# A change to a kernel

A Trainium2 kernel in Tile for eight cores. Each change is traced through the code before it is run; then its result is given, and at the end why.

## The inputs

From the reference program:

~~~python
D_MODEL = 1024
BATCH = 1
SEQ = 2048
DEPTH = 1
GLA_HEADS = 4
GLA_DK = 64
GLA_DV = 128
GLA_KEY_W = GLA_HEADS * GLA_DK
GLA_VAL_W = GLA_HEADS * GLA_DV
GLA_GATE_RANK = 16
GLA_GATE_NORMALIZER = 16.0
GLA_CHUNK = 64
POOL_GROUPS = 4
POOL_WINDOWS = (2, 4, 8, 16)
POOL_W = D_MODEL // 2
POOL_GW = POOL_W // POOL_GROUPS
IN_WIDTHS = (GLA_KEY_W, GLA_KEY_W, GLA_VAL_W, GLA_VAL_W, GLA_GATE_RANK, POOL_W, D_MODEL, D_MODEL)
D_IN = sum(IN_WIDTHS)
N_GROUPS = 4
EXPERTS_PER_GROUP = 8
N_EXPERTS = N_GROUPS * EXPERTS_PER_GROUP
TOP_K_IN_GROUP = 2
D_EXPERT = 256
MOE_BLOCK = 128
NORM_EPS = 1e-6
kernel_name = "hybrid_gla_pool_hmoe_block"
_drawn_inputs = setup_float32
def setup_float32(seed: int = 0) -> dict:
    key = jax.random.key(0)
    ks = jax.random.split(key, 24)
    L, D = DEPTH, D_MODEL
    nrm = lambda k, shape, s: jax.random.normal(k, shape, jnp.float32) * s
    return {
        "x": nrm(ks[0], (BATCH, SEQ, D), 1.0),
        "norm1_g": 1.0 + nrm(ks[1], (L, D), 0.05),
        "w_in": nrm(ks[2], (L, D, D_IN), D ** -0.5),
        "w_alpha_up": nrm(ks[3], (L, GLA_GATE_RANK, GLA_KEY_W), GLA_GATE_RANK ** -0.5),
        "b_alpha": nrm(ks[4], (L, GLA_KEY_W), 0.1),
        "gla_norm_g": 1.0 + nrm(ks[5], (L, GLA_VAL_W), 0.05),
        "w_gla_branch": nrm(ks[6], (L, GLA_VAL_W, D), GLA_VAL_W ** -0.5),
        "pool_w": nrm(ks[7], (L, POOL_GROUPS, POOL_GW, POOL_GW), POOL_GW ** -0.5),
        "pool_scale": 1.0 + nrm(ks[8], (L, POOL_W), 0.05),
        "w_pool_branch": nrm(ks[9], (L, POOL_W, D), POOL_W ** -0.5),
        "w_out": nrm(ks[10], (L, D, D), D ** -0.5),
        "norm2_g": 1.0 + nrm(ks[11], (L, D), 0.05),
        "w_router_group": nrm(ks[12], (L, D, N_GROUPS), D ** -0.5),
        "b_router_group": nrm(ks[13], (L, N_GROUPS), 0.01),
        "w_router_expert": nrm(ks[14], (L, N_GROUPS, D, EXPERTS_PER_GROUP), D ** -0.5),
        "b_router_expert": nrm(ks[15], (L, N_GROUPS, EXPERTS_PER_GROUP), 0.01),
        "w_exp_gate": nrm(ks[16], (L, N_EXPERTS, D, D_EXPERT), D ** -0.5),
        "w_exp_up": nrm(ks[17], (L, N_EXPERTS, D, D_EXPERT), D ** -0.5),
        "w_exp_down": nrm(ks[18], (L, N_EXPERTS, D_EXPERT, D), D_EXPERT ** -0.5),
        "norm_f_g": 1.0 + nrm(ks[19], (D,), 0.05),
    }
def setup_float32(seed=0):
    import zlib
    import numpy as np
    out = dict(_drawn_inputs(seed))
    spreads = {}
    factors = {'b_router_group': 6.509, 'b_router_expert': 4.598}
    for name, (base, spread) in spreads.items():
        noise = np.random.default_rng([zlib.crc32(name.encode()), seed]).standard_normal(out[name].shape)
        drawn = base * np.exp(spread * noise) if base else spread * noise
        out[name] = __import__('jax').numpy.asarray(drawn.astype(out[name].dtype))
    for name, factor in factors.items():
        out[name] = (out[name] * factor).astype(out[name].dtype)
    return out
def setup_inputs():
    return {k: jnp.asarray(v).astype(jnp.bfloat16) for k, v in setup_float32(0).items()}
~~~

## The kernel

This version passes the check below. Parts that the changes do not touch are left out, as marked.

~~~python
import numpy as np
import ml_dtypes
import concourse.bass as bass
from concourse import mybir
from concourse.libnrt import PhysicalAddress, get_dma_mask_from_physical, logical_to_physical_core_id
BF = mybir.dt.bfloat16
F32 = mybir.dt.float32
U32 = mybir.dt.uint32
ACT = mybir.ActivationFunctionType
ALU = mybir.AluOpType
AX = mybir.AxisListType
T = 256
HALO = 16
D = 1024
EPS = 1e-6
CAP = 32
HC, AT = 16, 10
SLOTS, TS = 2 * HC, 2 * AT
GROUPS = [list(range(8))]
AXES = ("core_a", "core_b", "hbm")
CQ, CK, CV, CR, CA, CU, CGG, CGP = 0, 256, 512, 1024, 1536, 1552, 2064, 3088
LNEXP, EXPTANH, SILU = "natural_log_exp_and_others", "exp_and_others", "silu_and_others"
def input_shard_spec():
    return {
        "x": (None, AXES, None),
    }
def _const_table():
    p = np.arange(128)
    ident = np.eye(128)
    causal = ((p[:, None] // 64) == (p[None, :] // 64)) & (p[:, None] <= p[None, :])
    tri = p[:, None] < p[None, :]
    ones = np.ones((128, 128))
    row = lambda a: np.broadcast_to(a.reshape(1, -1), (128, a.size))
    t = np.concatenate([ident, causal, tri, ones, ones / 128.0, row(np.arange(1, 33)), row(np.arange(32)),
                        row(np.arange(32) // 8), row(2 * np.arange(AT)[None] + np.arange(2)[:, None] + 1),
                        row(TS - 2 * np.arange(AT)[None] - np.arange(2)[:, None])], axis=1)
    return np.ascontiguousarray(t.astype(ml_dtypes.bfloat16))
C_ID, C_CAUSAL, C_TRI, C_ONES, C_MEAN, C_IOTA1, C_IOTA0, C_GIOTA, C_SLOT, C_END = 0, 128, 256, 384, 512, 640, 672, 704, 736, 736 + 2 * TS
def _core_table():
    rows = []
    for pid in range(8):
# ... lines 42 to 46 left out
        add = np.where(np.arange(8) < pid, 0.0, -1e30)
        sel = (np.arange(8) == pid - 1) * 1.0
        corr = np.ones((4, 16))
        if pid == 0:
            for g, w in enumerate((2, 4, 8, 16)):
# ... lines 52 to 55 left out
K_M, K_ADD, K_SEL, K_CORR, K_END = 0, 64, 72, 80, 144
V_G1, V_BAL, V_GNG, V_PSC, V_G2, V_END = 0, 8, 10, 14, 18, 26
V_SPLIT = 10
class _Pinned:
    def __init__(self, tc, eng):
        self._tc, self._eng = tc, eng
    def __getattr__(self, name):
        f = getattr(self._eng, name)
        return lambda *a, **k: self._tc.keep_in_program_order(f(*a, **k))
def kernel(tc, ins, outs):
    nc = tc.nc
    v, g, sy = nc.vector, nc.gpsimd, nc.sync
    s, pe, gp = _Pinned(tc, nc.scalar), _Pinned(tc, nc.tensor), _Pinned(tc, nc.gpsimd)
    vp = _Pinned(tc, v)
    out = outs[0]
# ... lines 71 to 73 left out
    with ExitStack() as st:
        P = st.enter_context(tc.sbuf_pool(name="persist", bufs=1))
        BIG = st.enter_context(tc.sbuf_pool(name="big", bufs=1))
        PS = st.enter_context(tc.tile_pool(name="ps", bufs=8, space=bass.MemoryType.PSUM))
        def ps(dtype=F32, n=512):
            return PS.tile([128, n], dtype, name="ps", tag="ps")
        w_in = BIG.tile([128, 8, 4112], BF, name="w_in", offset=0)
        OB = 65792
        wgla = BIG.tile([128, 4, 1024], BF, name="wgla", offset=OB)
        wpool = BIG.tile([128, 4, 1024], BF, name="wpool", offset=OB + 8192)
        wout = BIG.tile([128, 8, 1024], BF, name="wout", offset=OB + 16384)
        cbf = P.tile([128, C_END], BF, name="cbf")
        kst = P.tile([128, K_END], F32, name="kst")
        xt = P.tile([128, 2, D], BF, name="xt")
        gfb = P.tile([128, D], BF, name="gfb")
        g2b = P.tile([128, D], BF, name="g2b")
        vrow = P.tile([V_SPLIT, 128], BF, name="vrow")
        vrow2 = P.tile([V_END - V_SPLIT, 128], BF, name="vrow2")
        vec = P.tile([128, V_END], F32, name="vec")
        wal = P.tile([16, 256], BF, name="wal")
        plw = P.tile([128, 4, 128], BF, name="plw")
        wrb = P.tile([128, 8, 36], BF, name="wrb")
        brb = P.tile([128, 36], BF, name="brb")
        mT = P.tile([128, 8, T], BF, name="mT")
        PA_cm = tc.sbuf_pool(name="pa", bufs=1)
        PA = PA_cm.__enter__()
        hT = PA.tile([128, 8, T], BF, name="hT")
        sg = PA.tile([128, 8, T], BF, name="sg")
        sp = PA.tile([128, 8, T], BF, name="sp")
        srecv = PA.tile([128, 8, 322], F32, name="srecv")
        win = ins["w_in"][0].rearrange("(k p) c -> p k c", p=128)
        x3d = ins["x"][0].rearrange("(i p) d -> i p d", p=128)
        def vload(q, tile_, nm, o, n):
            q.dma_start(out=tile_[o:o + n, :], in_=ins[nm][0].rearrange("(k p) -> k p", p=128))
# ... lines 108 to 126 left out
        def late_loads(after):
            first = sy.dma_start(out=plw[:], in_=ins["pool_w"][0].rearrange("g c d -> c g d"))
            tc.add_manual_dep(first.ins, after.ins.name, mybir.DependencyInfo(mybir.DependencyClass.Sync, mybir.DependencyReason.DATA),
                              reason="exchange first")
            sy.dma_start(out=wpool[:], in_=ins["w_pool_branch"][0].rearrange("(k p) c -> p k c", p=128))
            sy.dma_start(out=wgla[:], in_=ins["w_gla_branch"][0].rearrange("(k p) c -> p k c", p=128))
            sy.dma_start(out=wout[:], in_=ins["w_out"][0].rearrange("(k p) c -> p k c", p=128))
            for gi in range(4):
                sy.dma_start(out=wrb[:, :, 8 * gi:8 * gi + 8],
                             in_=ins["w_router_expert"][0, gi].rearrange("(k p) e -> p k e", p=128))
            sy.dma_start(out=wrb[:, :, 32:36], in_=ins["w_router_group"][0].rearrange("(k p) e -> p k e", p=128))
            sy.dma_start(out=brb[:, 0:32],
                         in_=ins["b_router_expert"][0].rearrange("(o g) e -> o (g e)", o=1).broadcast_to([128, 32]))
            sy.dma_start(out=brb[:, 32:36], in_=ins["b_router_group"][0:1, :].broadcast_to([128, 4]))
            sy.dma_start(out=g2b[:], in_=ins["norm2_g"][0:1, :].broadcast_to([128, D]))
            sy.dma_start(out=gfb[:], in_=ins["norm_f_g"].rearrange("(o d) -> o d", o=1).broadcast_to([128, D]))
        ident = cbf[:, C_ID:C_ID + 128]
        causal = cbf[:, C_CAUSAL:C_CAUSAL + 128]
        tri = cbf[:, C_TRI:C_TRI + 128]
        ones = cbf[:, C_ONES:C_ONES + 128]
        mean = cbf[:, C_MEAN:C_MEAN + 128]
        iota1 = cbf[:, C_IOTA1:C_IOTA1 + 32]
# ... lines 149 to 152 left out
        epsb = P.tile([128, 1], F32, name="epsb")
        reset = PA.tile([128, T], F32, name="reset")
# ... lines 155 to 157 left out
        qpad = PA.tile([128, 2, 2, T], BF, name="qpad")
        kpad = PA.tile([128, 4, 256], BF, name="kpad")
        g.memset(qpad[64:128, :, 0, :], 0.0)
        g.memset(qpad[0:64, :, 1, :], 0.0)
        g.memset(kpad[:], 0.0)
        def rstd_from(dst, ss, n):
            s.activation(dst, ss, ACT.Ln, scale=1.0 / n, bias=epsb[:dst.shape[0]])
            s.activation(dst, dst, ACT.Exp, scale=-0.5)
        wsrc = P.tile([128, 128], BF, name="wsrc")
        v.memset(wsrc[:], 1.0)
        def keep_warm(n):
            pw = ps()
            for _ in range(n):
                pe.matmul(pw[:].rearrange("p (r f) -> p r f", r=4), lhsT=wsrc[:],
                          rhs=wsrc[:].unsqueeze(1).broadcast_to([128, 4, 128]), start=True, stop=True)
        keep_warm(9)
        s.preload_act_table_set(LNEXP)
        h0 = PA.tile([128, 2, D], BF, name="h0", tag="h0")
        junk = PA.tile([128, 2, D], BF, name="junk", tag="junk")
        ss1 = PA.tile([128, 2, 2], F32, name="ss1")
        rs1 = PA.tile([128, 2], F32, name="rs1")
# ... lines 179 to 184 left out
        pvec = ps(BF, 1024)
        pe.transpose(pvec[:, 0:V_SPLIT], vrow[:], ident[:V_SPLIT, :V_SPLIT])
        vp.tensor_tensor(rs1[:, 1:2], ss1[:, 1, 0:1], ss1[:, 1, 1:2], op=ALU.add)
        for i in range(2):
# ... lines 189 to 192 left out
        for i in range(2):
            keep_warm(2)
            for q in range(4):
                pt = ps(BF, 1024)
                for k in range(2):
                    pe.transpose(pt[:, k * 128:(k + 1) * 128], h0[:, i, (2 * q + k) * 128:(2 * q + k + 1) * 128], ident)
                cols = slice(i * 128, (i + 1) * 128)
                if (i, q) in ((0, 1), (0, 3), (1, 1)):
                    for k in range(2):
                        s.activation(hT[:, 2 * q + k, cols], pt[:, k * 128:(k + 1) * 128], ACT.Copy, scale=vc(V_G1 + 2 * q + k))
                else:
                    vp.tensor_tensor(hT[:, 2 * q:2 * q + 2, cols], pt[:, 0:256].rearrange("p (k t) -> p k t", k=2),
                                     vec[:, V_G1 + 2 * q:V_G1 + 2 * q + 2].unsqueeze(2).broadcast_to([128, 2, 128]), op=ALU.mult)
        def proj(dst, col, m=128):
            for k in range(8):
                pe.matmul(dst, lhsT=w_in[:, k, col:col + m], rhs=hT[:, k, :], start=k == 0, stop=k == 7)
        pal = ps()
        proj(pal[:16, 0:T], CA, m=16)
        alow = PA.tile([16, T], BF, name="alow")
# ... lines 212 to 215 left out
        for hp in range(2):
            pe.matmul(pz[:, hp * T:(hp + 1) * T], lhsT=wal[:, hp * 128:(hp + 1) * 128], rhs=alow[:], start=True, stop=True)
        proj(pk[:, T:2 * T], CK + 128)
        za = PA.tile([128, 2, T], F32, name="za", tag="f2k", bufs=5)
        zm = PA.tile([128, 2, T], F32, name="zm", tag="f2k", bufs=5)
        for hp in range(2):
# ... lines 222 to 226 left out
        bc = PA.tile([128, 2, T], F32, name="bc", tag="f2k", bufs=5)
        for hp in range(2):
            v.tensor_tensor_scan(bc[:, hp, :], reset[:], zm[:, hp, :], 0.0, op0=ALU.mult, op1=ALU.add)
        eb = PA.tile([128, 2, T], F32, name="eb", tag="f2k", bufs=5)
        enb = PA.tile([128, 2, T], F32, name="enb", tag="f2k", bufs=5)
        s.activation(enb[:], bc[:], ACT.Exp, scale=-1.0 / 16)
        s.activation(eb[:], bc[:], ACT.Exp, scale=1.0 / 16)
        dec = PA.tile([128, 2, 4], F32, name="dec")
        v.tensor_copy(dec[:], eb[:, :, 63::64])
        kdec = PA.tile([128, 2, T], BF, name="kdec")
        kend = PA.tile([128, 2, T], BF, name="kend")
        pq = ps()
        for hp in range(2):
            proj(pq[:, hp * T:(hp + 1) * T], CQ + hp * 128)
        v.tensor_tensor(kdec[:], pk[:].rearrange("p (h t) -> p h t", h=2), enb[:], op=ALU.mult)
        for hp in range(2):
            v.tensor_tensor(kend[:, hp, :].rearrange("p (n t) -> p n t", n=4),
                            kdec[:, hp, :].rearrange("p (n t) -> p n t", n=4),
                            dec[:, hp, :].unsqueeze(2).broadcast_to([128, 4, 64]), op=ALU.mult)
        pq3 = pq[:].rearrange("p (h t) -> p h t", h=2)
        vt = PA.tile([128, 2, 512], BF, name="vt")
        for i in range(2):
# ... lines 249 to 252 left out
        N = HALO + T
        uu = PA.tile([128, 4, N], F32, name="uu")
        for a in range(2):
            pu = ps()
            for b in range(2):
                proj(pu[:, b * T:(b + 1) * T], CU + (2 * a + b) * 128)
            s.copy(uu[:, 2 * a:2 * a + 2, HALO:], pu[:].rearrange("p (b t) -> p b t", b=2))
        pvec = ps(BF, 1024)
        nv = V_END - V_SPLIT
        pe.transpose(pvec[:, 0:nv], vrow2[:], ident[:nv, :nv])
        s.copy(vec[:, V_SPLIT:], pvec[:, 0:nv])
        for i in range(2):
            pt = ps(BF, 1024)
            for hp in range(2):
                pe.transpose(pt[:, hp * 128:(hp + 1) * 128], kend[:, hp, i * 128:(i + 1) * 128], ident)
            s.copy(kpad[0:64, 2 * i, :], pt[0:64, 0:256])
            v.tensor_copy(kpad[64:128, 2 * i + 1, :], pt[64:128, 0:256])
        inc = PA.tile([128, 4, 2, 128], F32, name="inc")
        for n in range(4):
            pi = ps()
            for hp in range(2):
                pe.matmul(pi[:, hp * 256:(hp + 1) * 256], lhsT=kpad[:, n, hp * 128:(hp + 1) * 128],
                          rhs=vt[:, n // 2, hp * 256:(hp + 1) * 256], start=True, stop=True)
            pi3 = pi[:].rearrange("p (h x) -> p h x", h=2)
            s.copy(inc[0:64, n], pi3[0:64, :, 0:128])
            v.tensor_copy(inc[64:128, n], pi3[64:128, :, 128:256])
        spay = PA.tile([128, 322], F32, name="spay")
        t2 = PA.tile([128, 2, 128], F32, name="t2")
        t3 = PA.tile([128, 2, 128], F32, name="t3")
        g.tensor_copy(spay[:, 258:322].rearrange("p (a t) -> p a t", a=4), uu[:, :, T:N])
        v.tensor_reduce(spay[:, 256:258], bc[:, :, 63::64], axis=AX.X, op=ALU.add)
        for hp in range(2):
            v.scalar_tensor_tensor(t2[:, hp], inc[:, 0, hp], dec[:, hp, 1:2], inc[:, 1, hp], op0=ALU.mult, op1=ALU.add)
            v.scalar_tensor_tensor(t3[:, hp], t2[:, hp], dec[:, hp, 2:3], inc[:, 2, hp], op0=ALU.mult, op1=ALU.add)
            last = v.scalar_tensor_tensor(spay[:, hp * 128:(hp + 1) * 128], t3[:, hp], dec[:, hp, 3:4], inc[:, 3, hp],
                                          op0=ALU.mult, op1=ALU.add)
        with tc.collective(replica_groups=GROUPS, shared_outs=[srecv[:]], sems=1) as cc:
            n_ = cc.remote_dma_broadcast_einops(srecv[:], spay[:], remote_sem=cc.sems[0], repeat="R p f -> S p R f")
            cc.wait_inc(cc.sems[0], n_, acquire=[srecv[:]])
        late_loads(last)
        for c in range(2):
            a, b = 64 * c, 64 * c + 64
            v.scalar_tensor_tensor(qpad[a:b, :, c, :], pq3[a:b], 0.125, eb[a:b], op0=ALU.mult, op1=ALU.mult)
        dcum = PA.tile([128, 2, 4], F32, name="dcum")
        v.tensor_tensor(dcum[:, :, 2:3], dec[:, :, 0:1], dec[:, :, 1:2], op=ALU.mult)
        v.tensor_tensor(dcum[:, :, 3:4], dcum[:, :, 2:3], dec[:, :, 2:3], op=ALU.mult)
        scT = PA.tile([128, 2, 2, 2, 128], BF, name="scT")
        for i in range(2):
            for hp in range(2):
                psx = ps()
                pe.matmul(psx[:, 0:256].rearrange("p (c t) -> p c t", c=2), lhsT=kdec[:, hp, i * 128:(i + 1) * 128],
                          rhs=qpad[:, hp, :, i * 128:(i + 1) * 128], start=True, stop=True)
                v.tensor_tensor(scT[:, i, hp], psx[:, 0:256].rearrange("p (c t) -> p c t", c=2),
                                causal.unsqueeze(1).broadcast_to([128, 2, 128]), op=ALU.mult)
        s.preload_act_table_set(EXPTANH)
        rr = PA.tile([128, 4, T], BF, name="rr")
        th = PA.tile([128, 4, T], F32, name="th", tag="th")
        for a in range(2):
            pr = ps()
            for b in range(2):
                proj(pr[:, b * T:(b + 1) * T], CR + (2 * a + b) * 128)
            pr3 = pr[:].rearrange("p (b t) -> p b t", b=2)
            s.activation(th[:, 2 * a:2 * a + 2], pr3, ACT.Tanh, scale=0.5)
            v.scalar_tensor_tensor(rr[:, 2 * a:2 * a + 2], th[:, 2 * a:2 * a + 2], 1.0, pr3, op0=ALU.add, op1=ALU.mult)
        def gate(col, dst, a):
            pg = ps()
            for b in range(2):
                proj(pg[:, b * T:(b + 1) * T], col + (2 * a + b) * 128)
            s.activation(dst[:, 2 * a:2 * a + 2], pg[:].rearrange("p (b t) -> p b t", b=2), ACT.Tanh, scale=0.5)
        gate(CGG, sg, 0)
        gate(CGG, sg, 1)
        hsel = PA.tile([128, 8, 64], F32, name="hsel", tag="f2k", bufs=5)
# ... lines 325 to 329 left out
        sA = PA.tile([128, 4, N], F32, name="sA")
        g.tensor_tensor(sA[:, :, 1:N], uu[:, :, 1:N], uu[:, :, 0:N - 1], op=ALU.add)
        lw3 = PA.tile([128, 2, 8, 8], F32, name="lw3")
        lw = PA.tile([128, 2, 8], F32, name="lw")
        for hp in range(2):
# ... lines 335 to 339 left out
        S0 = PA.tile([128, 2, 128], F32, name="S0")
        Sb = PA.tile([128, 4, 2, 128], BF, name="Sb")
        for c in range(7):
            for hp in range(2):
                f = slice(hp * 128, hp * 128 + 128)
                if c == 0:
                    vp.tensor_scalar(S0[:, hp], srecv[:, 0, f], lw[:, hp, 0:1], None, op0=ALU.mult)
                else:
                    vp.scalar_tensor_tensor(S0[:, hp], srecv[:, c, f], lw[:, hp, c:c + 1], S0[:, hp], op0=ALU.mult, op1=ALU.add)
        for hp in range(2):
# ... lines 350 to 357 left out
        sB = PA.tile([128, 3, N], F32, name="sB")
        dT = PA.tile([128, 4, T], BF, name="dT")
        def window(gi, src, w):
            g.tensor_tensor(src[:, HALO:2 * HALO], src[:, HALO:2 * HALO], kst[:, K_CORR + 16 * gi:K_CORR + 16 * gi + 16], op=ALU.mult)
            vp.scalar_tensor_tensor(dT[:, gi], src[:, HALO:N], 1.0 / w, uu[:, gi, HALO:N], op0=ALU.mult, op1=ALU.subtract)
# ... lines 363 to 365 left out
        oT = PA.tile([128, 4, T], BF, name="oT")
        o2 = PA.tile([128, 4, T], BF, name="o2", tag="junk")
        on = PA.tile([128, 4, T], F32, name="on", tag="th")
        ro = PA.tile([128, 4, T], F32, name="ro", tag="h0")
        pms = []
        for hp in range(2):
            po = ps()
            po3 = po[:].rearrange("p (c t) -> p c t", c=2)
            first = True
            for i in range(2):
                for c in range(2):
                    h = 2 * hp + c
                    pe.matmul(po3[:, c, i * 128:(i + 1) * 128], lhsT=vt[:, i, h * 128:(h + 1) * 128],
                              rhs=scT[:, i, hp, c, :], start=first, stop=False, skip_group_check=True)
                    first = False
            for n in range(4):
                pe.matmul(po3[:, :, n * 64:(n + 1) * 64], lhsT=Sb[:, n, hp], rhs=qpad[:, hp, :, n * 64:(n + 1) * 64],
                          start=False, stop=n == 3, skip_group_check=True)
            hs = slice(2 * hp, 2 * hp + 2)
            s.activation(o2[:, hs], po3, ACT.Square)
            for c in range(2):
# ... lines 387 to 391 left out
        mix = PA.tile([128, 4, T], BF, name="mix")
        gate(CGP, sp, 2)
        gate(CGP, sp, 3)
        for a in range(2):
            pm = ps()
            for b in range(2):
                gi = 2 * a + b
                pe.matmul(pm[:, b * T:(b + 1) * T], lhsT=plw[:, gi, :], rhs=dT[:, gi, :], start=True, stop=True)
            v.tensor_tensor(mix[:, 2 * a:2 * a + 2], pm[:].rearrange("p (b t) -> p b t", b=2),
                            vec[:, V_PSC + 2 * a:V_PSC + 2 * a + 2].unsqueeze(2).broadcast_to([128, 2, T]), op=ALU.mult)
        for hp in range(2):
            pm_ = ps()
            pe.matmul(pm_[:], lhsT=mean, rhs=o2[:, 2 * hp:2 * hp + 2].rearrange("p c t -> p (c t)"), start=True, stop=True)
            pms.append(pm_)
        s.preload_act_table_set(LNEXP)
        for hp in range(2):
            hs = slice(2 * hp, 2 * hp + 2)
            s.activation(ro[:, hs], pms[hp][:].rearrange("p (c t) -> p c t", c=2), ACT.Ln, bias=epsb[:])
            s.activation(ro[:, hs], ro[:, hs], ACT.Exp, scale=-0.5)
            v.scalar_tensor_tensor(oT[:, hs], on[:, hs], 0.5, ro[:, hs], op0=ALU.mult, op1=ALU.mult)
        m1 = PA.tile([128, 8, T], F32, name="m1")
        for a in range(4):
            pyp = ps()
            for b in range(2):
                d0 = (2 * a + b) * 128
                for k in range(4):
                    pe.matmul(pyp[:, b * T:(b + 1) * T], lhsT=wpool[:, k, d0:d0 + 128], rhs=mix[:, k, :], start=k == 0, stop=k == 3)
            ds = slice(2 * a, 2 * a + 2)
            v.scalar_tensor_tensor(m1[:, ds], sp[:, ds], 1.0, pyp[:].rearrange("p (b t) -> p b t", b=2), op0=ALU.add, op1=ALU.mult)
        for a in range(4):
            pyg = ps()
            for b in range(2):
                d0 = (2 * a + b) * 128
                for k in range(4):
                    pe.matmul(pyg[:, b * T:(b + 1) * T], lhsT=wgla[:, k, d0:d0 + 128], rhs=oT[:, k, :], start=k == 0, stop=k == 3)
            ds = slice(2 * a, 2 * a + 2)
            m2 = PA.tile([128, 2, T], F32, name="m2", tag="f2k", bufs=5)
            v.scalar_tensor_tensor(m2[:], sg[:, ds], 1.0, pyg[:].rearrange("p (b t) -> p b t", b=2), op0=ALU.add, op1=ALU.mult)
# ... lines 430 to 432 left out
        PC = st.enter_context(tc.sbuf_pool(name="pc", bufs=1, reuse_waits="tile"))
        def expert_load(dst, nm, e):
            return sy.dma_start(out=dst, in_=ins[nm][0][bass.ds(e, 1)].rearrange("o (k p) f -> p (o k) f", p=128))
        wg, wu, wd = [], [], []
        for j in range(4):
            o = j * 12288
            wg.append(BIG.tile([128, 8, 256], BF, name=f"wg{j}", offset=o))
            wu.append(BIG.tile([128, 8, 256], BF, name=f"wu{j}", offset=o + 4096))
            wd.append(BIG.tile([128, 2, 1024], BF, name=f"wd{j}", offset=o + 8192))
            for nm, dst in (("w_exp_gate", wg[j][:]), ("w_exp_up", wu[j][:]), ("w_exp_down", wd[j][:])):
                expert_load(dst, nm, pid * 4 + j)
        yr = BIG.tile([128, 4, 2, D], BF, name="yr", offset=49152)
        recv = BIG.tile([128, 4, 8, 256], BF, name="recv", offset=OB)
        yb = BIG.tile([128, 4, 2, D], BF, name="yb", offset=OB + 16384)
        R = lambda name, shape, dt=F32: PC.tile([128] + shape, dt, name=name)
        x2 = R("x2", [2, D])
        h2b = PC.tile([128, 2, D], BF, name="h2b", tag="h2b")
        xg = PC.tile([128, 2, D], BF, name="xg", tag="s23")
        x2T = PC.tile([128, 2, 2, 8, 128], BF, name="x2T", tag="x2T")
        xhl = PC.tile([128, 2, 2, D], BF, name="xhl", tag="xhl")
        jk2 = R("jk2", [D], BF)
        rs2 = R("rs2", [2])
        L = R("L", [2, 40])
# ... lines 456 to 461 left out
        NP = 4
# ... lines 463 to 465 left out
        def outproj(i, q):
            o, n = pieces[i][q]
            px = ps()
            for k in range(8):
                pe.matmul(px[:, 0:n], lhsT=mT[:, k, i * 128:(i + 1) * 128], rhs=wout[:, k, o:o + n], start=k == 0, stop=k == 7)
            f = slice(o, o + n)
            vp.scalar_tensor_tensor(xhl[:, i, 0, f], px[:, 0:n], 0.5, xt[:, i, f], op0=ALU.mult, op1=ALU.add)
            vp.scalar_tensor_tensor(x2[:, i, f], px[:, 0:n], 0.5, xt[:, i, f], op0=ALU.mult, op1=ALU.add)
            (vp if (i, q) in ((1, 1), (1, 2)) else g).tensor_tensor(xhl[:, i, 1, f], x2[:, i, f], xhl[:, i, 0, f], op=ALU.subtract)
            g.tensor_tensor(xg[:, i, f], x2[:, i, f], g2b[:, f], op=ALU.mult)
        def square2(i, q):
            f = slice(pieces[i][q][0], sum(pieces[i][q]))
            s.activation(jk2[:, f], x2[:, i, f], ACT.Square, accum_out=ss2[:, i, q:q + 1])
        def trans(i, q, hl):
            o, n = pieces[i][q]
            k0, kn = o // 128, n // 128
            pt = ps(BF, 1024)
            for kk in range(kn):
                pe.transpose(pt[:, kk * 128:(kk + 1) * 128], xhl[:, i, hl, (k0 + kk) * 128:(k0 + kk + 1) * 128], ident)
            (vp.tensor_copy if hl else s.copy)(x2T[:, i, hl, k0:k0 + kn], pt[:, 0:n].rearrange("p (k t) -> p k t", k=kn))
        def raw_logits(i, q, hl):
            if i not in plog:
                plog[i] = ps()
            o, n = pieces[i][q]
            for k in range(o // 128, (o + n) // 128):
                for wq in ((0,) if hl else (0, 1)):
                    pe.matmul(plog[i][:, 0:36], lhsT=x2T[:, i, hl, k], rhs=wrh[:, wq, k], start=(k, hl, wq) == (0, 0, 0),
                              stop=(k, hl) == (7, 1), skip_group_check=True)
        part = R("part", [2, NP])
        def partial2(i, q):
            if q == 0:
                vp.tensor_scalar(part[:, i, 0:1], ss2[:, i, 0:1], 1.0 / D, EPS, op0=ALU.mult, op1=ALU.add)
            else:
                vp.scalar_tensor_tensor(part[:, i, q:q + 1], ss2[:, i, q:q + 1], 1.0 / D, part[:, i, q - 1:q], op0=ALU.mult, op1=ALU.add)
        def rstd2(i):
            n = len(pieces[i])
            s.activation(rs2[:, i:i + 1], ss2[:, i, n - 1:n], ACT.Ln, scale=1.0 / D, bias=part[:, i, n - 2:n - 1])
            s.activation(rs2[:, i:i + 1], rs2[:, i:i + 1], ACT.Exp, scale=-0.5)
        def norm2(i):
            s.activation(h2b[:, i], xg[:, i], ACT.Copy, scale=rs2[:, i:i + 1])
        mx, mi = R("mx", [2, 2, 8]), R("mi", [2, 2, 8], U32)
        pen, em = R("pen", [2, 32]), R("em", [2, 32])
        M12, M, W = R("M12", [2, 2, 32], BF), R("M", [2, 32], BF), R("W", [2, 32])
# ... lines 509 to 511 left out
        Q = R("Q", [2, 32], BF)
        def choose(i):
            yield vp.scalar_tensor_tensor(L[:, i, 0:36], plog[i][:, 0:36], rs2[:, i:i + 1], br[:], op0=ALU.mult, op1=ALU.add)
            yield vp.max(mx[:, i, 0], L[:, i, 32:40])
            yield vp.max_index(mi[:, i, 0], mx[:, i, 0], L[:, i, 32:40])
            yield vp.tensor_tensor(pen[:, i], giu[:], mi[:, i, 0, 0:1].broadcast_to([128, 32]), op=ALU.not_equal)
            yield vp.scalar_tensor_tensor(em[:, i], pen[:, i], -1e30, L[:, i, 0:32], op0=ALU.mult, op1=ALU.add)
            yield vp.max(mx[:, i, 1], em[:, i])
            yield vp.max_index(mi[:, i, 1], mx[:, i, 1], em[:, i])
            yield vp.tensor_tensor(M12[:, i], iou[:].unsqueeze(1).broadcast_to([128, 2, 32]),
                                   mi[:, i, 1, 0:2].unsqueeze(2).broadcast_to([128, 2, 32]), op=ALU.is_equal)
            yield vp.tensor_tensor(M[:, i], M12[:, i, 0], M12[:, i, 1], op=ALU.add)
        def run(*seqs):
            for seq in seqs:
                for _ in seq:
                    pass
        pos = ps()
        pp, pn, pn1 = [pos[:, 0:32], pos[:, 32:64]], pos[:, 64:96], pos[:, 96:128]
        n0, cap1, ex0, kept = R("n0", [32]), R("cap1", [32]), R("ex0", [32]), R("kept", [32])
        capM, posS = R("capM", [32]), R("posS", [128])
        def position(i):
            for b in range(2):
                pe.matmul(pp[i], lhsT=tri, rhs=M12[:, i, b], start=b == 0, stop=b == 1)
        ng, gd, gsum = R("ng", [2]), R("gd", [2, 4]), R("gsum", [2])
        dv, wt, den = R("dv", [2]), R("wt", [2, 2]), R("den", [2])
        def gate_weights(i):
            c = slice(i, i + 1)
            vp.tensor_scalar(ng[:, c], mx[:, i, 0, 0:1], -1.0, None, op0=ALU.mult)
            s.activation(gd[:, i], L[:, i, 32:36], ACT.Exp, bias=ng[:, c], accum_out=gsum[:, c])
            vp.tensor_tensor(dv[:, c], mx[:, i, 1, 1:2], mx[:, i, 1, 0:1], op=ALU.subtract)
            s.activation(dv[:, c], dv[:, c], ACT.Exp)
        def gate_weights2(i):
            c = slice(i, i + 1)
            yield vp.scalar_tensor_tensor(den[:, c], dv[:, c], 1.0, gsum[:, c], op0=ALU.add, op1=ALU.mult)
            yield vp.reciprocal(wt[:, i, 0:1], den[:, c])
            yield vp.tensor_tensor(wt[:, i, 1:2], wt[:, i, 0:1], dv[:, c], op=ALU.mult)
            yield vp.tensor_scalar(W[:, i], M12[:, i, 0], wt[:, i, 0:1], None, op0=ALU.mult)
            yield vp.scalar_tensor_tensor(W[:, i], M12[:, i, 1], wt[:, i, 1:2], W[:, i], op0=ALU.mult, op1=ALU.add)
        oh = R("oh", [2, 4, 8 * TS], BF)
        ohw = R("ohw", [2, 4, 256], BF)
        wct = R("wct", [4, 2, 2, 128], BF)
        g.memset(ohw[:], 0.0)
        alo = (0, HC - AT)
        def weigh(i, j):
            gp.tensor_tensor(ohw[:, i, j].rearrange("p (h c a) -> p h c a", h=2, c=8)[:, :, :, alo[i]:alo[i] + AT],
                             oh[:, i, j].rearrange("p (c h a) -> p h c a", c=8, h=2),
                             W[:, i, j::4].unsqueeze(1).unsqueeze(3).broadcast_to([128, 2, 8, AT]), op=ALU.mult)
        def one_hot(i, j):
            vp.tensor_tensor(oh[:, i, j].rearrange("p (c x) -> p c x", c=8),
                             Q[:, i, j::4].unsqueeze(2).broadcast_to([128, 8, TS]),
                             slot_of[:, i].rearrange("p h a -> p (h a)").unsqueeze(1).broadcast_to([128, 8, TS]), op=ALU.is_equal)
        s01 = PC.tile([128, 2, 8, 8, 32], BF, name="s01", tag="s01")
        s23 = PC.tile([128, 2, 8, 8, 32], BF, name="s23b", tag="s23")
        send = [s01[:, 0], s01[:, 1], s23[:, 0], s23[:, 1]]
        pds = {}
        def place(j, i):
            for q in range(4):
                if (j, q) not in pds:
                    pds[j, q] = ps()
                for kk in range(2):
                    k = 2 * q + kk
                    dst = pds[j, q][:, kk * 256:(kk + 1) * 256].rearrange("p (x a) -> p x a", a=HC)[:, :, alo[i]:alo[i] + AT]
                    pe.matmul(dst, lhsT=h2b[:, i, k * 128:(k + 1) * 128], rhs=oh[:, i, j].rearrange("p (x a) -> p x a", a=AT),
                              start=(kk, i) == (0, 0), stop=(kk, i) == (1, 1), skip_group_check=True)
        def ship(j, q, eng):
            src = pds[j, q][:].rearrange("p (k c x) -> p c k x", k=2, c=8)
            (s.copy if eng is s else vp.tensor_copy)(send[j][:, :, 2 * q:2 * q + 2, :], src)
        c0, c1 = choose(0), choose(1)
        outproj(0, 0)
# ... lines 581 to 615 left out
        norm2(0)
        for _ in range(4):
            next(c0)
        next(c1)
        next(c0)
        next(c1)
        next(c0)
        next(c1)
        next(c0)
        next(c1)
        run(c0)
        next(c1)
        gate_weights(0)
        norm2(1)
        position(0)
        pe.matmul(pn, lhsT=ones, rhs=M[:, 0], start=True, stop=True)
        keep_warm(3)
        def slots0():
            yield vp.scalar_tensor_tensor(Q[:, 0], pp[0], 1.0, M[:, 0], op0=ALU.add, op1=ALU.mult)
            yield one_hot(0, 0)
            yield vp.tensor_scalar(n0[:], pn, float(TS), -float(SLOTS), op0=ALU.min, op1=ALU.add)
            yield vp.tensor_scalar(cap1[:], n0[:], -1.0, float(TS), op0=ALU.mult, op1=ALU.min)
        from itertools import zip_longest
        for _ in zip_longest(c1, slots0()):
            pass
        vp.tensor_tensor(capM[:], cap1[:], M[:, 1], op=ALU.mult)
        position(1)
        place(0, 0)
        pe.matmul(pn1, lhsT=ones, rhs=M[:, 1], start=True, stop=True)
        keep_warm(2)
        vp.scalar_tensor_tensor(kept[:], pp[1], 0.0, capM[:], op0=ALU.add, op1=ALU.is_lt)
        vp.scalar_tensor_tensor(Q[:, 1], pp[1], 1.0, kept[:], op0=ALU.add, op1=ALU.mult)
        one_hot(1, 0)
        one_hot(0, 1)
        one_hot(1, 1)
        cc_cm = tc.collective(replica_groups=GROUPS, shared_outs=[recv[:], yr[:]], sems=8)
        cc = cc_cm.__enter__()
        qov, ncnt, un = R("qov", [2, 32]), R("ncnt", [32]), R("un", [32])
        for j in range(4):
            if j:
                place(j, 0)
            place(j, 1)
            for q in range(4):
                ship(j, q, s if q in ((0, 2, 3) if j % 2 else (0, 2)) else v)
                if (j, q) == (0, 3):
                    vp.tensor_copy(posS[:], pos[:, 0:128])
            if j == 0:
# ... lines 663 to 698 left out
        ogu = PC.tile([128, 2, 8, 256], BF, name="ogu", tag="x2T")
        og, ou, od = ogu[:, 0], ogu[:, 1], R("od", [2, 1024], BF)[:]
        e_top = nc.values_load(cmi[0:1, 0:1], engines=[mybir.EngineType.SP], min_val=0, max_val=31)
        def prefetch(after):
            for nm, dst in (("w_exp_gate", og), ("w_exp_up", ou), ("w_exp_down", od)):
                q = expert_load(dst, nm, e_top)
                tc.add_manual_dep(q.ins, after.ins.name, mybir.DependencyInfo(mybir.DependencyClass.Sync, mybir.DependencyReason.DATA),
                                  reason="exchange first")
        def swiglu(dst, wg_, wu_, rhs, n, pg, pu):
            for pp_, w_ in ((pg, wg_), (pu, wu_)):
                for f in range(2):
                    for k in range(8):
                        nc.tensor.matmul(pp_[:, f * n:(f + 1) * n], lhsT=w_[:, k, f * 128:(f + 1) * 128], rhs=rhs[:, k, :],
                                         start=k == 0, stop=k == 7)
            nc.scalar.activation(osl[:, 0:2 * n], pg[:, 0:2 * n], ACT.Silu)
            v.tensor_tensor(dst, osl[:, 0:2 * n], pu[:, 0:2 * n], op=ALU.mult)
        osl = R("osl", [512])
        wcto = PC.tile([CAP, 2, 128], BF, name="wcto")
        ox, oac1, oy = R("ox", [8, CAP], BF), R("oac1", [2, CAP], BF), PC.tile([CAP, D], BF, name="oy")
        g.memset(oy[:, 0:1], 0.0)
        def overflow_rows():
            pt, b1 = ps(BF, 1024), ps()
            for i in range(2):
                pe.transpose(pt[0:CAP, i * 128:(i + 1) * 128], ohwo[:, i], ident)
            for k in range(8):
                for i in range(2):
                    pe.matmul(b1[:, k * CAP:(k + 1) * CAP], lhsT=h2b[:, i, k * 128:(k + 1) * 128], rhs=oho[:, i],
                              start=i == 0, stop=i == 1)
            v.tensor_copy(wcto[:].rearrange("a i t -> a (i t)"), pt[0:CAP, 0:256])
            v.tensor_copy(ox[:].rearrange("p k a -> p (k a)"), b1[:, 0:8 * CAP])
        def overflow(pcs, over, more):
            with tc.If(over > 0):
                pt, b1, b2, b3 = ps(BF, 1024), ps(), ps(), ps()
                swiglu(oac1[:].rearrange("p f x -> p (f x)"), og, ou, ox, CAP, b2, b3)
                for c in range(2):
                    py = b2 if c else b1
                    for f in range(2):
                        nc.tensor.matmul(py[0:CAP, :], lhsT=oac1[:, f, :], rhs=od[:, f, c * 512:(c + 1) * 512], start=f == 0, stop=f == 1)
                    (nc.scalar.copy if c else v.tensor_copy)(oy[:, c * 512:(c + 1) * 512], py[0:CAP, :])
                for i in range(2):
                    for c in range(2):
                        nc.tensor.matmul(pcs[i, c][:], lhsT=wcto[:, i, :], rhs=oy[:, c * 512:(c + 1) * 512], start=False, stop=False,
                                         skip_group_check=True)
                with tc.If(more > 0):
                    cap2, Wov, left = R("cap2", [32]), R("Wov", [2, 32]), R("left", [32], I32)
                    hTo, oac, ow = R("hTo", [8, T], BF), R("oac", [2, T], BF), R("ow", [2])
                    yw = R("yw", [512], BF)
                    v.tensor_scalar(cap2[:], eqm[:], float(CAP), 0.5, op0=ALU.mult, op1=ALU.add)
                    v.tensor_tensor(left[:], ncnt[:], cap2[:], op=ALU.is_gt)
                    for i in range(2):
                        v.tensor_tensor(Wov[:, i], qov[:, i], cap2[:], op=ALU.is_gt)
                        v.tensor_tensor(Wov[:, i], Wov[:, i], W[:, i], op=ALU.mult)
                        for k in range(8):
                            nc.tensor.transpose(pt[:, k * 128:(k + 1) * 128], h2b[:, i, k * 128:(k + 1) * 128], ident)
                        v.tensor_copy(hTo[:, :, i * 128:(i + 1) * 128], pt[:].rearrange("p (k t) -> p k t", k=8))
                    with tc.For_i(0, 32) as e:
                        n_e = nc.values_load(left[0:1, bass.ds(e, 1)], min_val=0, max_val=1)
                        with tc.If(n_e > 0):
                            for nm, dst in (("w_exp_gate", og), ("w_exp_up", ou), ("w_exp_down", od)):
                                expert_load(dst, nm, e)
                            v.tensor_copy(ow[:].unsqueeze(2), Wov[:, :, bass.ds(e, 1)])
                            swiglu(oac[:].rearrange("p f x -> p (f x)"), og, ou, hTo, T, b2, b3)
                            for i in range(2):
                                for c in range(2):
                                    py = (b1, b2)[c]
                                    for f in range(2):
                                        nc.tensor.matmul(py[:], lhsT=oac[:, f, i * 128:(i + 1) * 128], rhs=od[:, f, c * 512:(c + 1) * 512],
                                                         start=f == 0, stop=f == 1)
                                    v.tensor_scalar(yw[:], py[:], ow[:, i:i + 1], None, op0=ALU.mult)
                                    nc.tensor.matmul(pcs[i, c][:], lhsT=ident, rhs=yw[:], start=False, stop=False, skip_group_check=True)
        def weights_T(j):
            pt = ps(BF, 1024)
            for h in range(2):
                for i in range(2):
                    pe.transpose(pt[:, (2 * h + i) * 128:(2 * h + i + 1) * 128], ohw[:, i, j, h * 128:(h + 1) * 128], ident)
            v.tensor_copy(wct[:, j], pt[:, 0:512].rearrange("p (h i t) -> p h i t", h=2, i=2))
        acs = {}
        def gate_up(j):
            pg, pu = ps(), ps()
            rj = recv[:, j].rearrange("p r (k h a) -> p k h r a", k=8, h=2)
            for (pp_, w_) in ((pg, wg[j]), (pu, wu[j])):
                for f in range(2):
                    for k in range(8):
                        pe.matmul(pp_[:, f * 256:(f + 1) * 256].rearrange("p (h r a) -> p h r a", h=2, r=8),
                                  lhsT=w_[:, k, f * 128:(f + 1) * 128], rhs=rj[:, k], start=k == 0, stop=k == 7)
            sl = PC.tile([128, 512], F32, name="sl", bufs=2)
            ac = PC.tile([128, 2, 256], BF, name="ac", bufs=2)
            s.activation(sl[:], pg[:], ACT.Silu)
            last_ = v.tensor_tensor(ac[:].rearrange("p f x -> p (f x)"), sl[:], pu[:], op=ALU.mult)
            acs[j] = ac
            return last_
        def down(j):
            ac = acs[j]
            for h in range(2):
                for c in range(2):
                    py = ps()
                    for f in range(2):
                        pe.matmul(py[:], lhsT=ac[:, f, h * 128:(h + 1) * 128], rhs=wd[j][:, f, c * 512:(c + 1) * 512],
                                  start=f == 0, stop=f == 1)
                    (s.copy if c else v.tensor_copy)(yb[:, j, h, c * 512:(c + 1) * 512], py[:])
            n_ = cc.remote_dma_broadcast_einops(yr[:, j].rearrange("p h d -> p (h d)"), yb[:, j].rearrange("p h d -> p (h d)"),
                                                remote_sem=cc.sems[4 + j], rearrange="R (S a) f -> S (R a) f")
            cc.wait_inc(cc.sems[4 + j], n_, acquire=[yr[:, j]])
        pcs = {}
        def combine(i, c, js):
            if (i, c) not in pcs:
                pcs[i, c] = ps()
                for hl in range(2):
                    pe.matmul(pcs[i, c][:], lhsT=ident, rhs=xhl[:, i, hl, c * 512:(c + 1) * 512], start=hl == 0, stop=False,
                              skip_group_check=True)
            for j in js:
                for h in range(2):
                    pe.matmul(pcs[i, c][:], lhsT=wct[:, j, h, i], rhs=yr[:, j, h, c * 512:(c + 1) * 512],
                              start=False, stop=(j, h) == (3, 1), skip_group_check=True)
        for c in range(2):
            combine(0, c, ())
        weights_T(0)
        weights_T(1)
        gate_up(0)
        weights_T(2)
        weights_T(3)
        prefetch(gate_up(1))
        over = nc.values_load(flags[0:1, 0:1], min_val=0, max_val=2 * T)
        more = nc.values_load(flags[0:1, 1:2], min_val=0, max_val=2 * T)
        overflow_rows()
        down(0)
        gate_up(2)
        down(1)
        gate_up(3)
        down(2)
        down(3)
        cc_cm.__exit__(None, None, None)
        stage = BIG.tile([128, 8, 2, D], BF, name="stage", offset=0)
        x3 = PC.tile([128, 2, D], F32, name="x3", tag="s01")
        ss3, rs3 = R("ss3", [2, 2]), R("rs3", [2])
        fo = PC.tile([128, 2, D], BF, name="fo", tag="h2b")
        for c in range(2):
            combine(0, c, (0, 1, 2))
        for c in range(2):
            combine(1, c, ())
        overflow(pcs, over, more)
        nc.scalar.copy(jk2[0:1, 0:1], oy[0:1, 0:1])
        s.preload_act_table_set(LNEXP)
        with tc.collective(replica_groups=GROUPS, shared_outs=[stage[:]], sems=4) as c3:
            for i in range(2):
                for c in range(2):
                    combine(i, c, (0, 1, 2, 3) if i else (3,))
                    f = slice(c * 512, (c + 1) * 512)
                    s.activation(jk2[:, f], pcs[i, c][:], ACT.Square, accum_out=ss3[:, i, c:c + 1])
                    if c == 0:
                        vp.tensor_scalar(ss3[:, i, 0:1], ss3[:, i, 0:1], 1.0 / D, EPS, op0=ALU.mult, op1=ALU.add)
                    vp.tensor_tensor(x3[:, i, f], pcs[i, c][:], gfb[:, f], op=ALU.mult)
                s.activation(rs3[:, i:i + 1], ss3[:, i, 1:2], ACT.Ln, scale=1.0 / D, bias=ss3[:, i, 0:1])
                s.activation(rs3[:, i:i + 1], rs3[:, i:i + 1], ACT.Exp, scale=-0.5)
# ... lines 853 to 855 left out
            for arm in tc.SwitchCoreId([mybir.EngineType.Pool, mybir.EngineType.SP], n=128):
# ... lines 857 to 866 left out
                for step in ((0, None), (0, 0), (1, None), (0, 1), (1, 0), (1, 1)):
                    i, far = step
                    if far is None:
                        sy.dma_start(out=rows[i][:, 0], in_=fo[:, i])
                        continue
                    rs = range(4, 8) if far else range(1, 4)
                    total = sum(bin(mask_of(logical_to_physical_core_id(base + q, arm.node_id_4))).count("1") for q in rs)
                    part = stage[:, rs[0]:rs[-1] + 1, i]
# ... lines 875 to 877 left out
~~~

## The check

Each version is built for the chip and then run in the instruction-level simulator with its race detector on. The run must end, and the outputs must be finite and agree with the reference within bounds. A version can fail by a data race, a semaphore race, a deadlock, NaN or inf, wrong values, a read of memory that it has not written, or a refusal by the build. The simulator fills memory that was never written with NaN and refuses most reads of bytes that still belong to an earlier tile. Tile gives a tile its slot at its first write; tiles of one tag take their slots in the order in which the code first writes them, while other ready work may be reordered; a deadlock over slots is found when the kernel is built. The race detector takes semaphore waits and drains, with what follows from them, as order. Queue order serves between TensorE's matmuls and transposes, except in the row-tile case below; on another engine it does not order a compute instruction's write after an earlier compute instruction's read, whatever the distance. It also counts as data races, when nothing orders them, two engines on one PSUM bank and 32-partition quadrant, reads included; two matmuls from different row tiles of one tiling mode into one bank and quadrant; and two Pool instructions in which different Q7 cores both read or both write the same 16 partitions, the cores being counted from each operand's start partition. A wait on an engine's compute instruction covers its earlier compute instructions. Most reads of SBUF or PSUM bytes last written under another tensor's name are refused, padding included.

## Change 1, to the kernel above

~~~diff
--- before.py
+++ after.py
@@ -267,6 +267,12 @@
                 pe.transpose(pt[:, hp * 128:(hp + 1) * 128], kend[:, hp, i * 128:(i + 1) * 128], ident)
             s.copy(kpad[0:64, 2 * i, :], pt[0:64, 0:256])
             v.tensor_copy(kpad[64:128, 2 * i + 1, :], pt[64:128, 0:256])
+        psx = {}
+        for i in range(2):
+            for hp in range(2):
+                psx[i, hp] = ps()
+                pe.matmul(psx[i, hp][:, 0:256].rearrange("p (c t) -> p c t", c=2), lhsT=kdec[:, hp, i * 128:(i + 1) * 128],
+                          rhs=qpad[:, hp, :, i * 128:(i + 1) * 128], start=True, stop=True)
         inc = PA.tile([128, 4, 2, 128], F32, name="inc")
         for n in range(4):
             pi = ps()
@@ -299,10 +305,7 @@
         scT = PA.tile([128, 2, 2, 2, 128], BF, name="scT")
         for i in range(2):
             for hp in range(2):
-                psx = ps()
-                pe.matmul(psx[:, 0:256].rearrange("p (c t) -> p c t", c=2), lhsT=kdec[:, hp, i * 128:(i + 1) * 128],
-                          rhs=qpad[:, hp, :, i * 128:(i + 1) * 128], start=True, stop=True)
-                v.tensor_tensor(scT[:, i, hp], psx[:, 0:256].rearrange("p (c t) -> p c t", c=2),
+                v.tensor_tensor(scT[:, i, hp], psx[i, hp][:, 0:256].rearrange("p (c t) -> p c t", c=2),
                                 causal.unsqueeze(1).broadcast_to([128, 2, 128]), op=ALU.mult)
         s.preload_act_table_set(EXPTANH)
         rr = PA.tile([128, 4, T], BF, name="rr")
@@ -627,9 +630,21 @@
         next(c1)
         gate_weights(0)
         norm2(1)
+        pcs = {}
+        def combine(i, c, js):
+            if (i, c) not in pcs:
+                pcs[i, c] = ps()
+                for hl in range(2):
+                    pe.matmul(pcs[i, c][:], lhsT=ident, rhs=xhl[:, i, hl, c * 512:(c + 1) * 512], start=hl == 0, stop=False,
+                              skip_group_check=True)
+            for j in js:
+                for h in range(2):
+                    pe.matmul(pcs[i, c][:], lhsT=wct[:, j, h, i], rhs=yr[:, j, h, c * 512:(c + 1) * 512],
+                              start=False, stop=(j, h) == (3, 1), skip_group_check=True)
         position(0)
         pe.matmul(pn, lhsT=ones, rhs=M[:, 0], start=True, stop=True)
-        keep_warm(3)
+        for c in range(2):
+            combine(0, c, ())
         def slots0():
             yield vp.scalar_tensor_tensor(Q[:, 0], pp[0], 1.0, M[:, 0], op0=ALU.add, op1=ALU.mult)
             yield one_hot(0, 0)
@@ -641,10 +656,10 @@
         vp.tensor_tensor(capM[:], cap1[:], M[:, 1], op=ALU.mult)
         position(1)
         place(0, 0)
-        pe.matmul(pn1, lhsT=ones, rhs=M[:, 1], start=True, stop=True)
         keep_warm(2)
         vp.scalar_tensor_tensor(kept[:], pp[1], 0.0, capM[:], op0=ALU.add, op1=ALU.is_lt)
         vp.scalar_tensor_tensor(Q[:, 1], pp[1], 1.0, kept[:], op0=ALU.add, op1=ALU.mult)
+        pe.matmul(pn1, lhsT=ones, rhs=M[:, 1], start=True, stop=True)
         one_hot(1, 0)
         one_hot(0, 1)
         one_hot(1, 1)
@@ -735,10 +750,12 @@
                     for f in range(2):
                         nc.tensor.matmul(py[0:CAP, :], lhsT=oac1[:, f, :], rhs=od[:, f, c * 512:(c + 1) * 512], start=f == 0, stop=f == 1)
                     (nc.scalar.copy if c else v.tensor_copy)(oy[:, c * 512:(c + 1) * 512], py[0:CAP, :])
-                for i in range(2):
-                    for c in range(2):
-                        nc.tensor.matmul(pcs[i, c][:], lhsT=wcto[:, i, :], rhs=oy[:, c * 512:(c + 1) * 512], start=False, stop=False,
-                                         skip_group_check=True)
+                for c in range(2):
+                    b4 = b3 if c else b1
+                    f = slice(c * 512, (c + 1) * 512)
+                    nc.tensor.matmul(b4[:], lhsT=wcto[:, 1, :], rhs=oy[:, f], start=True, stop=True)
+                    v.tensor_tensor(xhl[:, 1, 1, f], b4[:], xhl[:, 1, 1, f], op=ALU.add)
+                    nc.tensor.matmul(pcs[0, c][:], lhsT=wcto[:, 0, :], rhs=oy[:, f], start=False, stop=False, skip_group_check=True)
                 with tc.If(more > 0):
                     cap2, Wov, left = R("cap2", [32]), R("Wov", [2, 32]), R("left", [32], I32)
                     hTo, oac, ow = R("hTo", [8, T], BF), R("oac", [2, T], BF), R("ow", [2])
@@ -765,7 +782,11 @@
                                         nc.tensor.matmul(py[:], lhsT=oac[:, f, i * 128:(i + 1) * 128], rhs=od[:, f, c * 512:(c + 1) * 512],
                                                          start=f == 0, stop=f == 1)
                                     v.tensor_scalar(yw[:], py[:], ow[:, i:i + 1], None, op0=ALU.mult)
-                                    nc.tensor.matmul(pcs[i, c][:], lhsT=ident, rhs=yw[:], start=False, stop=False, skip_group_check=True)
+                                    if i:
+                                        lo = xhl[:, 1, 1, c * 512:(c + 1) * 512]
+                                        v.tensor_tensor(lo, yw[:], lo, op=ALU.add)
+                                    else:
+                                        nc.tensor.matmul(pcs[0, c][:], lhsT=ident, rhs=yw[:], start=False, stop=False, skip_group_check=True)
         def weights_T(j):
             pt = ps(BF, 1024)
             for h in range(2):
@@ -799,19 +820,6 @@
             n_ = cc.remote_dma_broadcast_einops(yr[:, j].rearrange("p h d -> p (h d)"), yb[:, j].rearrange("p h d -> p (h d)"),
                                                 remote_sem=cc.sems[4 + j], rearrange="R (S a) f -> S (R a) f")
             cc.wait_inc(cc.sems[4 + j], n_, acquire=[yr[:, j]])
-        pcs = {}
-        def combine(i, c, js):
-            if (i, c) not in pcs:
-                pcs[i, c] = ps()
-                for hl in range(2):
-                    pe.matmul(pcs[i, c][:], lhsT=ident, rhs=xhl[:, i, hl, c * 512:(c + 1) * 512], start=hl == 0, stop=False,
-                              skip_group_check=True)
-            for j in js:
-                for h in range(2):
-                    pe.matmul(pcs[i, c][:], lhsT=wct[:, j, h, i], rhs=yr[:, j, h, c * 512:(c + 1) * 512],
-                              start=False, stop=(j, h) == (3, 1), skip_group_check=True)
-        for c in range(2):
-            combine(0, c, ())
         weights_T(0)
         weights_T(1)
         gate_up(0)
@@ -834,8 +842,6 @@
         fo = PC.tile([128, 2, D], BF, name="fo", tag="h2b")
         for c in range(2):
             combine(0, c, (0, 1, 2))
-        for c in range(2):
-            combine(1, c, ())
         overflow(pcs, over, more)
         nc.scalar.copy(jk2[0:1, 0:1], oy[0:1, 0:1])
         s.preload_act_table_set(LNEXP)
~~~

### Trace

1. The hunks, in order.
 - Hunk 1 adds a dict `psx`, four `ps()` tiles (tag "ps", 8 slots, one bank each) and four matmuls reading `kdec` and `qpad`. It sits after the `kpad` copies and before `inc`.
 - Hunk 2 removes those matmuls from the `scT` loop; the multiply by `causal` now reads `psx[i, hp]`.
 - Hunk 3 moves `pcs` and `combine` up before `position(0)`, and replaces `keep_warm(3)` with `combine(0, c, ())` for c = 0, 1.
 - Hunk 4 moves the `pn1` matmul (columns 96:128 of the `pos` bank) after `kept` and `Q[:, 1]`.
 - Hunk 5, in `overflow`, adds row block 1 into `xhl[:, 1, 1]` through `b1`/`b3` and DVE; row block 0 still goes into `pcs[0, c]`.
 - Hunk 6 does the same in the `more` loop, through `yw`.
 - Hunk 7 removes the old `pcs`, `combine` and the two early calls.
 - Hunk 8 removes the `combine(1, c, ())` calls before `overflow`.

2. Hunk 1, operand `kdec`. The new matmul takes `lhsT=kdec[:, hp, i * 128:(i + 1) * 128]`. The writer is `v.tensor_tensor(kdec[:], pk[:]..., enb[:], op=ALU.mult)`, printed before `kend`, and so before the new lines. It writes all 128 partitions and both hp. This operand is ready.

3. Hunk 1, operand `qpad`. The tile is `[128, 2, 2, T]`, with axes (hp, c, t). The new matmul reads `qpad[:, hp, :, i * 128:(i + 1) * 128]`: all 128 partitions and both c. Which lines write those bytes before the matmul?
 - `g.memset(qpad[64:128, :, 0, :], 0.0)` covers partitions 64 to 127 for c = 0.
 - `g.memset(qpad[0:64, :, 1, :], 0.0)` covers partitions 0 to 63 for c = 1.
 - `v.scalar_tensor_tensor(qpad[a:b, :, c, :], pq3[a:b], 0.125, eb[a:b], ...)` covers 0:64 for c = 0 and 64:128 for c = 1.

 The third line stands after `late_loads(last)`. It lies in the unchanged text between hunks 1 and 2, and the diff does not move it.

4. First trip, i = 0, hp = 0: columns 0:128 are read. For c = 0, partitions 64:128 are zero and partitions 0:64 have no writer yet. For c = 1, partitions 0:64 are zero and 64:128 have no writer yet. Middle trip, i = 0, hp = 1: the same halves of the other hp. Last trip, i = 1, hp = 1: columns 128:256, the same halves. Each trip reads 64 x 128 unwritten elements for each c.

5. Could the scheduler place the DVE write first? Dependencies come from access history in the order the code is traced. When the matmul is traced, the only recorded writes to `qpad` are the two memsets, so it waits on those alone. The later DVE write then becomes a write after a read: it waits for the matmul. So the order is fixed the wrong way round, on every schedule. No race is left, because Tile orders the pair.

6. Could an unseen line fill the halves? The left-out lines 249 to 252 are the body of the `vt` loop, and 155 to 157 come before `qpad` exists. The source `pq3` is defined only after `pq` is projected, and the printed STT is the write of the scaled q into both halves. Nothing printed fills them earlier.

7. Do those bytes hold an older tile's data? `qpad` is allocated in `pa`, `bufs=1`, with its own name as tag; no printed tile lived in that slot earlier. So the halves are memory never written, filled with NaN. A product of NaN with the finite `kdec` rows is summed over K = 128, so each column of `psx[i, hp]` is NaN, and `scT` would inherit it through the `causal` multiply, a product and not a select. The offending act is the read itself, which comes before any such result.

8. PSUM slots around hunk 1: is there a slot deadlock? `pq` stays live until the STT on `qpad`, the four `psx` stay live until `scT`, which makes 5 of 8. The `pi` tiles rotate in the other three, freed by the `inc` copies on ScalarE and VectorE. The STT's wait for the psx matmuls is met by PE alone. No cycle arises.

9. Hunk 3. `combine(0, c, ())` needs `xhl[:, 0]`, written by `outproj(0, q)`, whose first call is printed before and whose remaining calls fall in left-out lines 581 to 615, ahead of the logits that `choose` consumes. `wct` and `yr` are defined, and unread with `js=()`. Slots: `pos` 1, `pcs` 2, `pds` for j = 0 4, and one keep_warm bank, 8 in all. `plog[0]` and `plog[1]` were read by the first steps of `c0` and `c1`, so their slots free up. With j = 1, `place` needs the banks of the earlier `ship` calls, which VectorE and ScalarE drain independently. Later `gate_up` and `down` held two `pcs` banks before the change too.

10. Hunk 4. `pn1` with `start=True` clears `has_written` bits of the `pos` bank, as the Trainium skill's PSUM page states: a first matmul clears bits over the bank, not data. `pp[1]` was completed by `position(1)` earlier, and no open group remains in the bank. The reads of `pp[1]` by `kept` and `Q` now precede `pn1`, and Tile serializes a PE write against a DVE read of one bank. `posS` copies `pos[:, 0:128]` later, after `pn1`. This hunk holds.

11. Hunks 5, 6 and 8. `b4 = b1` for c = 0: `b1[0:CAP]` held the down-projection and was copied to `oy` before the new matmul overwrites it. `b3` served `swiglu` as `pu`, already consumed. VectorE gets one PSUM input, `b4`, and one SBUF input, `xhl`, which is within the rule of at most one PSUM tensor input. `combine(1, c, ...)` now runs first inside the `c3` block, after `overflow`, so it reads the updated `xhl[:, 1, 1]`, and `pcs[1, c]` is not touched in `overflow`. The correction is rounded to bf16 together with the low part, a small error. Live banks there: `pcs` 2 plus `pt, b1, b2, b3`, six in all.

12. Weighing. The only fault met on every schedule is in hunk 1: the score matmuls read the two q halves of `qpad` before the `scalar_tensor_tensor` that first writes them, and the dependency tracker fixes that order. It occurs early in the kernel, ahead of the exchange. The remaining hunks trace clean. The expected failure is a read of never-written memory; the alternative label is the NaN that such a read would carry into `psx` and `scT`.

Verdict before the run: it reads memory that it has not written, or goes out of bounds (chance of passing: 3 in 100).

### Result

The version read memory that it had not written, or went out of bounds.

~~~text
concourse.bass_interp.WorkerFailure: Worker process crashed during simulation: 1 (exit code 1), 2 (exit code 1), 3 (exit code 1), 4 (exit code 1), 5 (exit code 1), 6 (exit code 1), 7 (exit code 1), 8 (exit code 1)
Worker 1 raised RuntimeError: Attempt to read data for sbuf tensor qpad_156 (id: 29) accessed memory that's partially uninitialized
(The other workers' errors are in this exception's `raised`, and on stderr.)
~~~

## Trying a fix

Steps 3 to 5 found it: `qpad_156`, "partially uninitialized", is `qpad`, read by the `psx` matmuls of hunk 1 before the `scalar_tensor_tensor` writes its q halves. The repair must put that write first; moving it up keeps the scores ahead of `inc`.

~~~diff
--- before.py
+++ after.py
@@ -268,4 +268,7 @@
             s.copy(kpad[0:64, 2 * i, :], pt[0:64, 0:256])
             v.tensor_copy(kpad[64:128, 2 * i + 1, :], pt[64:128, 0:256])
+        for c in range(2):
+            a, b = 64 * c, 64 * c + 64
+            v.scalar_tensor_tensor(qpad[a:b, :, c, :], pq3[a:b], 0.125, eb[a:b], op0=ALU.mult, op1=ALU.mult)
         psx = {}
         for i in range(2):
@@ -297,7 +300,4 @@
             cc.wait_inc(cc.sems[0], n_, acquire=[srecv[:]])
         late_loads(last)
-        for c in range(2):
-            a, b = 64 * c, 64 * c + 64
-            v.scalar_tensor_tensor(qpad[a:b, :, c, :], pq3[a:b], 0.125, eb[a:b], op0=ALU.mult, op1=ALU.mult)
         dcum = PA.tile([128, 2, 4], F32, name="dcum")
         v.tensor_tensor(dcum[:, :, 2:3], dec[:, :, 0:1], dec[:, :, 1:2], op=ALU.mult)
~~~

`pq3` and `eb` are complete before the moved write, and the two memsets supply the other halves, so each `psx` matmul now waits for all of `qpad`. The bank of `pq` is released earlier, leaving four `psx` banks and four for `pi`. The remaining risk lies in the later hunks, whose run the crash hid: the bf16 correction in `xhl`. Chance of passing: 86 in 100.

The patched version passed the check.

The run confirms that, with the q write traced before the `psx` matmuls, build and simulation pass with all eight hunks in place; it was not run on a chip. No run tested the later hunks alone, and none shows that the `over` and `more` arms were entered. The patch cures the fault. It gives up only the q write's place behind the `spay` work; placing the `psx` matmuls behind the old write would also mend it, but lose their lead over `inc`.

## Why change 1 failed

Tile tracks dependencies in traced order, a rule of the language with which the message agrees: on an SBUF tile such as `qpad`, a read waits for the writes traced before it, not for those traced after it, and a write traced later waits for the read. Before the change the score matmuls stood behind the q write, which protected them.

A chip would be harmed. By the code, the matmul would multiply whatever those SBUF bytes hold, hence wrong scores. This was not run on a chip.

The trace in hindsight. The forecast before the first run was right, by the right cause. Steps 3 to 5 decided it, and they hold.

In step 9 the sum "8 in all" is a snapshot, and the step rests on left-out lines 581 to 615 for `xhl`. Step 6 rests partly on left-out lines; the message settles that they do not fill all of the bytes read.

The patched version keeps all eight hunks and moves only the q write, so its build settles the doubts on slots and its pass settles, for the simulator, the `pn1` move in that combination. It settles the `xhl` correction only as far as the run entered `tc.If(over > 0)` and `tc.If(more > 0)`, which is not shown.

To carry over. When any instruction is moved earlier in a Tile kernel, check for each operand that every partition and column it reads has a writer traced before the new place, half-tile memsets counted separately from the data.
